# A change to a kernel

A Trainium2 kernel in Tile for eight cores. Each change is traced through the code before it is run; then its result is given, and at the end why.

## The inputs

From the reference program:

~~~python
D_MODEL = 1024
BATCH = 1
SEQ = 512
DEPTH = 1
N_META = 16
BLOCK_Q = 128
DIFF_HEADS = 8
DIFF_HEAD_DIM = 64
DIFF_V_DIM = 2 * DIFF_HEAD_DIM
DIFF_QK = DIFF_HEADS * 2 * DIFF_HEAD_DIM
DIFF_WIDTH = DIFF_HEADS * DIFF_V_DIM
SB_HEADS = 16
SB_HEAD_DIM = 64
SB_WIDTH = SB_HEADS * SB_HEAD_DIM
IN_SIZES = [DIFF_QK, DIFF_QK, DIFF_WIDTH, DIFF_WIDTH,
            SB_WIDTH, SB_WIDTH, SB_WIDTH, SB_WIDTH,
            D_MODEL, D_MODEL]
IN_OFFSETS = [int(v) for v in np.cumsum(IN_SIZES)[:-1]]
N_IN = int(sum(IN_SIZES))
DN_ALPHA = (2.0 * DEPTH) ** 0.25
DN_BETA = (8.0 * DEPTH) ** -0.25
LN_EPS = 1e-5
RMS_EPS = 1e-5
kernel_name = 'hybrid_diffattn_stickbreaking_gated_merge'
_drawn_inputs = setup_float32
def setup_float32(seed: int = 0) -> dict:
    key = jax.random.key(0)
    ks = jax.random.split(key, 14)
    f32 = jnp.float32
    x = jax.random.normal(ks[0], (BATCH, SEQ, D_MODEL), f32)
    meta_tokens = jax.random.normal(ks[1], (N_META, D_MODEL), f32)
    emb_ln_g = 1.0 + 0.02 * jax.random.normal(ks[2], (D_MODEL,), f32)
    emb_ln_b = 0.02 * jax.random.normal(ks[3], (D_MODEL,), f32)
    col_scale = np.concatenate([np.full((n,), DN_BETA if i in (2, 6) else 1.0, np.float32)
                                for i, n in enumerate(IN_SIZES)])
    w_in = jax.random.normal(ks[4], (DEPTH, D_MODEL, N_IN), f32) * (D_MODEL ** -0.5) * jnp.asarray(col_scale)
    b_gate = 0.01 * jax.random.normal(ks[5], (DEPTH, 2, D_MODEL), f32)
    diff_lambda = 0.1 * jax.random.normal(ks[6], (DEPTH, 4, DIFF_HEAD_DIM), f32)
    diff_subln_g = 1.0 + 0.02 * jax.random.normal(ks[7], (DEPTH, DIFF_V_DIM), f32)
    w_br_diff = jax.random.normal(ks[8], (DEPTH, DIFF_WIDTH, D_MODEL), f32) * (DIFF_WIDTH ** -0.5) * DN_BETA
    w_br_sb = jax.random.normal(ks[9], (DEPTH, SB_WIDTH, D_MODEL), f32) * (SB_WIDTH ** -0.5) * DN_BETA
    w_out = jax.random.normal(ks[10], (DEPTH, D_MODEL, D_MODEL), f32) * (D_MODEL ** -0.5) * DN_BETA
    ln_g = 1.0 + 0.02 * jax.random.normal(ks[11], (DEPTH, D_MODEL), f32)
    ln_b = 0.02 * jax.random.normal(ks[12], (DEPTH, D_MODEL), f32)
    return {'x': x, 'meta_tokens': meta_tokens, 'emb_ln_g': emb_ln_g, 'emb_ln_b': emb_ln_b,
            'w_in': w_in, 'b_gate': b_gate, 'diff_lambda': diff_lambda, 'diff_subln_g': diff_subln_g,
            'w_br_diff': w_br_diff, 'w_br_sb': w_br_sb, 'w_out': w_out, 'ln_g': ln_g, 'ln_b': ln_b}
def setup_float32(seed=0):
    import zlib
    import numpy as np
    out = dict(_drawn_inputs(seed))
    spreads = {}
    factors = {'meta_tokens': 4.293,
     'emb_ln_g': 2.765,
     'emb_ln_b': 2.734,
     'b_gate': 34.679,
     'diff_lambda': 5.519,
     'diff_subln_g': 34.807,
     'ln_g': 7.984,
     'ln_b': 8.168}
    for name, (base, spread) in spreads.items():
        noise = np.random.default_rng([zlib.crc32(name.encode()), seed]).standard_normal(out[name].shape)
        drawn = base * np.exp(spread * noise) if base else spread * noise
        out[name] = __import__('jax').numpy.asarray(drawn.astype(out[name].dtype))
    for name, factor in factors.items():
        out[name] = (out[name] * factor).astype(out[name].dtype)
    return out
def setup_inputs():
    return {k: jnp.asarray(v).astype(jnp.bfloat16) for k, v in setup_float32(0).items()}
~~~

## The kernel

This version passes the check below. Lines that stand in the diff are not repeated here, as marked.

~~~python
import numpy as np
import ml_dtypes
from concourse import mybir, bass
AF = mybir.ActivationFunctionType
ALU = mybir.AluOpType
bf = mybir.dt.bfloat16
f32 = mybir.dt.float32
f32r = mybir.dt.float32r
EPS = 1e-5
ALPHA = 2.0 ** 0.25
NEG = -1e30
GROUPS = [list(range(8))]
Q0 = [max(0, 128 * j - 16) for j in range(5)]
NC = [512 - q for q in Q0]
OFF = [0, 512, 912, 1184, 1328]
def input_shard_spec():
    return {}
def _consts():
    p = np.arange(128)
    ident = np.eye(128, dtype=np.float32)
    negtri = -(p[:, None] >= p[None, :]).astype(np.float32)
    c = np.arange(144)
    mask = np.where(p[:, None] < c[None, :], 0.0, NEG).astype(np.float32)
    grp = 0.125 * (p[:, None] // 8 == p[None, :] // 8).astype(np.float32)
    blob = np.concatenate([ident, negtri, mask, grp], axis=1).astype(ml_dtypes.bfloat16)
    same = (p[:, None] % 64 == p[None, :] % 64).astype(np.float32)
    sign = np.where(p < 64, 0.5, -0.5).astype(np.float32)
    fold = np.concatenate([0.5 * same, same * sign[:, None], ident], axis=1).astype(np.float32)
    slopes = 2.0 ** (-8.0 * np.arange(1, 9) / 8)
    alibi = (slopes[:, None] * np.arange(528)[None, :]).astype(np.float32)
    return blob, fold, alibi
def kernel(tc, ins, outs):
    nc = tc.nc
    out = outs[0]
    x = ins["x"]
    pid = nc.partition_id()
    blob_h, fold_h, alibi_h = _consts()
    blob_d = nc.inline_tensor(blob_h, name="cblob")
    fold_d = nc.inline_tensor(fold_h, name="cfold")
    alibi_d = nc.inline_tensor(alibi_h, name="calibi")
    import contextlib
    es = contextlib.ExitStack()
    ET = mybir.EngineType
# ... lines 44 to 51 stand in the diff
        def ptb():
            return pp.tile([128, 1024], bf, name="p")
        xt = [sb.tile([128, 1024], bf, name=f"x{j}") for j in range(4)]
# ... lines 55 to 63 stand in the diff
        nc.scalar.dma_start(out=blob[:], in_=blob_d[:, :])
        nc.scalar.dma_start(out=rows[0:8, :], in_=ins["emb_ln_g"].rearrange("(k p) -> k p", p=128))
        ident = blob[:, 0:128]
        maskneg = blob[:, 256:400]
        wv_ = ins["w_in"][0].rearrange("(k p) (b c) -> p k b c", p=128, b=10)
        wblk = {}
        def load_w(b):
            t = sb.tile([128, 8, 128], bf, name=f"w{b}")
            nc.sync.dma_start(out=t[:], in_=wv_[:, :, b, bass.ds(pid * 128, 128)])
            wblk[b] = t
        load_w(4)
        nc.sync.dma_start(out=rows[8:16, :], in_=ins["emb_ln_b"].rearrange("(k p) -> k p", p=128))
        nc.sync.dma_start(out=rows[16:17, :], in_=ins["diff_subln_g"][:, :])
        nc.sync.dma_start(out=rows[17:19, :], in_=ins["b_gate"][0, :, bass.ds(pid * 128, 128)])
        load_w(5)
        load_w(0)
        load_w(1)
        wvt = sb.tile([128, 8, 2, 128], bf, name="wvt")
        nc.sync.dma_start(out=wvt[:, :, 1, :], in_=wv_[:, :, 6, bass.ds(pid * 128, 128)])
        nc.sync.dma_start(out=wvt[:, :, 0, :], in_=wv_[:, :, 2, bass.ds(pid * 128, 128)])
        Bt = sb.tile([128, 528], f32, name="Bt")
# ... lines 85 to 101 stand in the diff
        rowg = {}
        for nm in ("emb_ln_g", "emb_ln_b", "ln_g", "ln_b"):
            rowg[nm] = sb.tile([128, 512], bf, name="r" + nm)
        for h in range(2):
            hs = slice(64 * h, 64 * h + 64)
            cs = slice(512 * h, 512 * h + 512)
            nc.sync.dma_start(out=xr[hs, :], in_=x[0, bass.ds(pid * 64, 64), cs])
# ... lines 109 to 114 stand in the diff
        mhalf = sb.tile([128, 1], f32, name="mhalf")
        m1 = sb.tile([128, 128], f32, name="m1")
        grp = sb.tile([128, 128], f32, name="grp")
        negtri = sb.tile([128, 128], f32r, name="negtri")
        negones = sb.tile([128, 128], f32r, name="negones")
        def rsqrt_pool(dst, src, n=128, neg=False):
            e = sm.tile([128, 1], f32, name="rsq")
            nc.gpsimd.tensor_scalar(e[:n], src, -1.0 if neg else 1.0, EPS, op0=ALU.mult, op1=ALU.add)
# ... lines 123 to 135 stand in the diff
                st = sm.tile([128, 2, 6], f32, name="st")
                nc.vector.bn_stats(st[:, 0, :], xt[j][:, 0:512])
                nc.vector.bn_stats(st[:, 1, :], xt[j][:, 512:1024])
                mv = sm.tile([128, 2], f32, name="mv")
                nc.vector.bn_aggr(mv[:], st[:].rearrange("p a b -> p (a b)"))
                mean[j] = mv[:, 0:1]
                rstd[j] = sm.tile([128, 1], f32, name="rs")
                rsqrt_pool(rstd[j][:], mv[:, 1:2])
            asum = {}
            def stats_act(j):
                asum[j] = sm.tile([128, 2], f32, name="as")
                nc.scalar.activation(junk[:], xt[j][:], AF.Identity, scale=1.0 / 1024, accum_out=asum[j][:, 0:1])
                nc.scalar.activation(junk[:], xt[j][:], AF.Square, scale=1.0 / 32, accum_out=asum[j][:, 1:2])
            def stats_fin(j):
                m2 = asum[j]
                nv = sm.tile([128, 1], f32, name="nv")
                nc.vector.scalar_tensor_tensor(nv[:], m2[:, 0:1], m2[:, 0:1], m2[:, 1:2], op0=ALU.mult, op1=ALU.subtract)
                mean[j] = m2[:, 0:1]
                rstd[j] = sm.tile([128, 1], f32, name="rs")
                rsqrt_pool(rstd[j][:], nv[:], neg=True)
            xh = {}
            def apply(j):
# ... lines 158 to 225 stand in the diff
                        nc.tensor.matmul(dst_ps[:, d:d + c1 - c0], lhsT=w[:, k, :], rhs=hT[:, k, c0:c1], start=(k == 0), stop=(k == 7))
            QA, QB, QF = (16, 256, 0), (256, 528, 240), (16, 528, 0)
            KA, KB, KF, KC = (0, 256, 0), (256, 512, 256), (0, 512, 0), (512, 528, 0)
# ... lines 229 to 310 stand in the diff
        sem = dict(zip(list(ex) + ["oa"], cc.sems))
        inc = {}
        def send(nm, src):
# ... lines 314 to 431 stand in the diff
            mv = sm.tile([128, 2], f32, name="fmv")
            nc.vector.bn_aggr(mv[:], st[:])
            ps = pt()
            nc.tensor.matmul(ps[:, 0:2], lhsT=fold[:, 0:128], rhs=mv[:], start=True, stop=True)
            nc.tensor.matmul(ps[:, 2:3], lhsT=fold[:, 128:256], rhs=mv[:, 0:1], start=True, stop=True)
            md = sm.tile([128, 3], f32, name="fmd")
            nc.vector.tensor_copy(md[:], ps[:, 0:3])
            vv = sm.tile([128, 1], f32, name="fvv")
            nc.vector.scalar_tensor_tensor(vv[:], md[:, 2:3], md[:, 2:3], md[:, 1:2], op0=ALU.mult, op1=ALU.add)
# ... lines 441 to 454 stand in the diff
            p = pt()
            for cb in range(4):
                for R in range(8):
                    nc.tensor.matmul(p[:, 64 * cb:64 * cb + 64], lhsT=w[:, R, 512 * half + 128 * cb:512 * half + 128 * cb + 128], rhs=YA[:, R, :],
                                     start=(R == 0), stop=(R == 7))
            return p[:, 0:256]
        recv("ys")
# ... lines 462 to 470 stand in the diff
        for half in range(2):
            p = branch(wtail["w_br_diff"], ex["yd"], half)
            nc.vector.tensor_tensor(mdm[:, half, :], p, ex["md"][:, 4 * half:4 * half + 4, :].rearrange("p a b -> p (a b)"), op=ALU.mult)
            nc.vector.tensor_tensor(mg[:, 4 * half:4 * half + 4, :].rearrange("p a b -> p (a b)"), mdm[:, half, :], ms[:, half, :], op=ALU.add)
        for k in range(8):
            for h in range(2):
                nc.tensor.matmul(po[64 * h:64 * h + 64, :], lhsT=mg[:, k, :], rhs=wtail["w_out"][:, k, 512 * h:512 * h + 512],
                                 start=False, stop=(k == 7), skip_group_check=True)
        md, rs = fold_stats(po[:])
        zg = sb.tile([128, 512], f32, name="zg")
        nc.vector.scalar_tensor_tensor(zg[:], po[:], md[:, 0:1], rowg["ln_g"][:], op0=ALU.subtract, op1=ALU.mult)
        ob = sb.tile([128, 512], bf, name="ob")
        nc.vector.scalar_tensor_tensor(ob[:], zg[:], rs[:], rowg["ln_b"][:], op0=ALU.mult, op1=ALU.add)
        n = cc.remote_dma_broadcast_einops(oa[:], ob[:], remote_sem=sem["oa"], repeat="R p f -> S p R f")
        cc.wait_inc(sem["oa"], n, acquire=[oa[:]])
        ov = out[0].rearrange("(R r) (h c) -> h r R c", r=64, h=2)
        nc.sync.dma_start(out=ov[0], in_=oa[0:64])
        nc.scalar.dma_start(out=ov[1], in_=oa[64:128])
~~~

## The check

Each version is built for the chip and then run in the instruction-level simulator with its race detector on. The run must end, and the outputs must be finite and agree with the reference within bounds. A version can fail by a data race, a semaphore race, a deadlock, NaN or inf, wrong values, a read of memory that it has not written, or a refusal by the build. The simulator fills memory that was never written with NaN and refuses most reads of bytes that still belong to an earlier tile. Tile gives a tile its slot at its first write; tiles of one tag take their slots in the order in which the code first writes them, while other ready work may be reordered; a deadlock over slots is found when the kernel is built. The race detector takes semaphore waits and drains, with what follows from them, as order. Queue order serves between TensorE's matmuls and transposes, except in the row-tile case below; on another engine it does not order a compute instruction's write after an earlier compute instruction's read, whatever the distance. It also counts as data races, when nothing orders them, two engines on one PSUM bank and 32-partition quadrant, reads included; two matmuls from different row tiles of one tiling mode into one bank and quadrant; and two Pool instructions in which different Q7 cores both read or both write the same 16 partitions, the cores being counted from each operand's start partition. A wait on an engine's compute instruction covers its earlier compute instructions. Most reads of SBUF or PSUM bytes last written under another tensor's name are refused, padding included.

## Change 1, to the kernel above

~~~diff
--- before.py
+++ after.py
@@ -44,8 +44,8 @@
     with es:
         es.enter_context(nc.allow_non_contiguous_dma(reason="column blocks"))
         sb = es.enter_context(tc.sbuf_pool(name="sb", bufs=1))
-        wk = es.enter_context(tc.sbuf_pool(name="wk", bufs=2))
-        sm = es.enter_context(tc.sbuf_pool(name="sm", bufs=6))
+        wk = es.enter_context(tc.sbuf_pool(name="wk", bufs=3))
+        sm = es.enter_context(tc.sbuf_pool(name="sm", bufs=8))
         pp = es.enter_context(tc.psum_pool(name="pp", bufs=8))
         def pt():
             return pp.tile([128, 512], f32, name="p")
@@ -55,9 +55,9 @@
         x4 = sb.tile([128, 128], bf, name="x4")
         blob = sb.tile([128, 528], bf, name="blob")
         rows = sb.tile([19, 128], bf, name="rows")
-        nc.sync.dma_start(out=xt[0][0:16, :], in_=ins["meta_tokens"][:, :])
-        nc.sync.dma_start(out=xt[0][16:128, :], in_=x[0, 0:112, :])
-        nc.scalar.dma_start(out=xt[1][:, :], in_=x[0, 112:240, :])
+        nc.sync.dma_start(out=xt[1][:, :], in_=x[0, 112:240, :])
+        nc.scalar.dma_start(out=xt[0][0:16, :], in_=ins["meta_tokens"][:, :])
+        nc.scalar.dma_start(out=xt[0][16:128, :], in_=x[0, 0:112, :])
         nc.sync.dma_start(out=xt[2][:, :], in_=x[0, 240:368, :])
         nc.scalar.dma_start(out=xt[3][:, :], in_=x[0, 368:496, :])
         nc.sync.dma_start(out=x4[:], in_=x[0, 496:512, :].rearrange("r (k p) -> (r k) p", p=128))
@@ -85,17 +85,8 @@
         nc.sync.dma_start(out=Bt[:], in_=alibi_d[bass.ds(pid, 1), :].to_broadcast([128, 528]))
         lp = sb.tile([128, 4, 64], bf, name="lp")
         nc.sync.dma_start(out=lp[:], in_=ins["diff_lambda"][0:1].to_broadcast([128, 4, 64]))
-        for b in (7, 3, 8, 9):
-            load_w(b)
-        wtail = {}
-        for nm in ("w_br_sb", "w_br_diff", "w_out"):
-            t = sb.tile([128, 8, 1024], bf, name="t" + nm)
-            wtail[nm] = t
-        def load_tail(nm):
-            src = ins[nm][0].rearrange("(k p) c -> p k c", p=128)
-            for hh in range(2):
-                nc.sync.dma_start(out=wtail[nm][:, 4 * hh:4 * hh + 4, :], in_=src[:, 4 * hh:4 * hh + 4, :])
-        load_tail("w_br_sb")
+        load_w(3)
+        load_w(7)
         fold = sb.tile([128, 384], f32, name="fold")
         nc.sync.dma_start(out=fold[:], in_=fold_d[:, :])
         xr = sb.tile([128, 512], bf, name="xr")
@@ -109,6 +100,17 @@
             for nm in rowg:
                 v = ins[nm] if len(ins[nm].shape) == 1 else ins[nm][0]
                 nc.sync.dma_start(out=rowg[nm][hs, :], in_=v[cs].partition_broadcast(64))
+        load_w(8)
+        load_w(9)
+        wtail = {}
+        for nm in ("w_br_sb", "w_br_diff", "w_out"):
+            t = sb.tile([128, 8, 1024], bf, name="t" + nm)
+            wtail[nm] = t
+        def load_tail(nm):
+            src = ins[nm][0].rearrange("(k p) c -> p k c", p=128)
+            for hh in range(2):
+                nc.sync.dma_start(out=wtail[nm][:, 4 * hh:4 * hh + 4, :], in_=src[:, 4 * hh:4 * hh + 4, :])
+        load_tail("w_br_sb")
         load_tail("w_br_diff")
         load_tail("w_out")
         hT = sb.tile([128, 8, 528], bf, name="hT")
@@ -123,13 +125,14 @@
             nc.gpsimd.tensor_tensor(dst, e[:n], mhalf[:n], op=ALU.pow)
         warm = sb.tile([128, 512], bf, name="warm")
         nc.vector.memset(warm[:], 0.0)
-        with tc.manual_schedule(engines={ET.DVE, ET.Activation, ET.Pool, ET.PE}):
+        wact = sb.tile([128, 1], bf, name="wact")
+        es.enter_context(tc.manual_schedule(engines={ET.DVE, ET.Activation, ET.Pool, ET.PE}))
+        if True:
             nc.gpsimd.memset(mhalf[:], -0.5)
             nc.gpsimd.memset(m1[:], -1.0)
             nc.gpsimd.tensor_copy(negones[:], m1[:])
+            nc.scalar.activation(wact[:], warm[:, 0:1], AF.Softplus)
             wp = pt()
-            for i in range(8):
-                nc.tensor.matmul(wp[:], lhsT=warm[:, 0:128], rhs=warm[:], start=True, stop=True)
             mean, rstd = {}, {}
             junk = sb.tile([128, 1024], bf, name="junk")
             def stats_dve(j):
@@ -158,68 +161,74 @@
                 xh[j] = sb.tile([128, 1024], bf, name=f"xh{j}")
                 nc.vector.tensor_scalar(xh[j][:], xt[j][:], mean[j], rstd[j][:], op0=ALU.subtract, op1=ALU.mult)
             tp = {}
+            BK = [(0, 0), (1, 0), (0, 1), (1, 1), (0, 2), (1, 2), (0, 3), (2, 0)]
+            def warmup(n):
+                for _ in range(n):
+                    nc.tensor.matmul(wp[:], lhsT=warm[:, 0:128], rhs=warm[:], start=True, stop=True)
             def transp(j):
                 g = j // 2
                 if g not in tp:
-                    tp[g] = (ptb(), ptb())
+                    tp[g] = (ptb(), ptb(), ptb())
                 for k in range(8):
-                    o = 256 * (k % 4) + 128 * (j % 2)
-                    nc.tensor.transpose(tp[g][k // 4][:, o:o + 128], xh[j][:, 128 * k:128 * k + 128], ident)
-            def evac(g, k, act):
-                src = tp[g][k // 4][:, 256 * (k % 4):256 * (k % 4) + 256]
+                    b, o = BK[k]
+                    o = 256 * o + 128 * (j % 2)
+                    nc.tensor.transpose(tp[g][b][:, o:o + 128], xh[j][:, 128 * k:128 * k + 128], ident)
+            def evac(g, k):
+                b, o = BK[k]
+                src = tp[g][b][:, 256 * o:256 * o + 256]
                 dst = hT[:, k, 256 * g:256 * g + 256]
-                if act:
+                if b == 1:
                     nc.scalar.activation(dst, src, AF.Identity, bias=cols[:, 8 + k:9 + k], scale=cols[:, k:k + 1])
                 else:
                     nc.vector.tensor_scalar(dst, src, cols[:, k:k + 1], cols[:, 8 + k:9 + k], op0=ALU.mult, op1=ALU.add)
-            stats_dve(0)
-            stats_act(1)
+            warmup(15)
+            stats_act(0)
+            stats_dve(1)
             stats_dve(2)
+            apply(1)
+            transp(1)
+            warmup(3)
             nc.gpsimd.tensor_copy(grp[:], blob[:, 400:528])
-            stats_fin(1)
-            apply(0)
-            transp(0)
+            stats_dve(3)
+            stats_fin(0)
+            apply(2)
+            transp(2)
+            warmup(1)
             st4 = sm.tile([128, 6], f32, name="st4")
             nc.vector.bn_stats(st4[:], x4[:])
             mv4 = sm.tile([128, 2], f32, name="mv4")
             nc.vector.bn_aggr(mv4[:], st4[:])
+            apply(0)
+            transp(0)
             nc.vector.scalar_tensor_tensor(mv4[:, 1:2], mv4[:, 0:1], mv4[:, 0:1], mv4[:, 1:2], op0=ALU.mult, op1=ALU.add)
             ps4 = pt()
             nc.tensor.matmul(ps4[:, 0:2], lhsT=grp[:], rhs=mv4[:], start=True, stop=True)
             rowp = ptb()
             nc.tensor.transpose(rowp[:, 0:19], rows[:, :], ident[:19, :19])
-            apply(1)
             cols = sb.tile([128, 19], f32, name="cols")
             nc.vector.tensor_copy(cols[:], rowp[:, 0:19])
-            transp(1)
-            stats_act(3)
+            apply(3)
+            transp(3)
+            warmup(3)
+            for k in range(8):
+                evac(0, k)
             m4 = sm.tile([128, 2], f32, name="m4")
             nc.vector.tensor_copy(m4[:], ps4[:, 0:2])
             nv4 = sm.tile([128, 1], f32, name="nv4")
             nc.vector.scalar_tensor_tensor(nv4[:], m4[:, 0:1], m4[:, 0:1], m4[:, 1:2], op0=ALU.mult, op1=ALU.subtract)
             rs4 = sm.tile([128, 1], f32, name="rs4")
             rsqrt_pool(rs4[:], nv4[:], neg=True)
-            apply(2)
-            transp(2)
-            stats_fin(3)
-            for k in (0, 2):
-                evac(0, k, False)
-                evac(0, k + 1, True)
+            for k in range(8):
+                evac(1, k)
             xh4 = sb.tile([128, 128], bf, name="xh4")
             nc.vector.tensor_scalar(xh4[:], x4[:], m4[:, 0:1], rs4[:], op0=ALU.subtract, op1=ALU.mult)
             tp4 = ptb()
-            nc.tensor.transpose(tp4[:, 0:128], xh4[:], ident)
-            apply(3)
-            transp(3)
-            for k in (4, 6):
-                evac(0, k, False)
-                evac(0, k + 1, True)
             t4 = sb.tile([128, 16, 8], f32, name="t4")
-            nc.vector.tensor_tensor(t4[:], tp4[:, 0:128].rearrange("p (r k) -> p r k", k=8), cols[:, 0:8].unsqueeze(1).to_broadcast([128, 16, 8]), op=ALU.mult)
-            nc.vector.tensor_tensor(hT[:, :, 512:528].rearrange("p k r -> p r k"), t4[:], cols[:, 8:16].unsqueeze(1).to_broadcast([128, 16, 8]), op=ALU.add)
+            def last_rows():
+                nc.tensor.transpose(tp4[:, 0:128], xh4[:], ident)
+                nc.vector.tensor_tensor(t4[:], tp4[:, 0:128].rearrange("p (r k) -> p r k", k=8), cols[:, 0:8].unsqueeze(1).to_broadcast([128, 16, 8]), op=ALU.mult)
+                nc.vector.tensor_tensor(hT[:, :, 512:528].rearrange("p k r -> p r k"), t4[:], cols[:, 8:16].unsqueeze(1).to_broadcast([128, 16, 8]), op=ALU.add)
             nc.gpsimd.tensor_copy(negtri[:], blob[:, 128:256])
-            for k in range(8):
-                evac(1, k, k % 2 == 1)
             def projT(w, pieces, dst_ps):
                 for (c0, c1, d) in pieces:
                     for k in range(8):
@@ -229,82 +238,70 @@
             pq, pk, pk2 = pt(), pt(), pt()
             projT(wblk[4], [QA], pq)
             projT(wblk[5], [KA], pk)
+            last_rows()
+            projT(wblk[5], [KB], pk)
             projT(wblk[4], [QB], pq)
-            projT(wblk[5], [KB], pk)
             projT(wblk[5], [KC], pk2)
         qs = sb.tile([128, 512], f32r, name="qs")
         ks = sb.tile([128, 640], f32r, name="ks")
-        nc.gpsimd.memset(m1[:, 0:112], 0.0)
-        nc.gpsimd.tensor_copy(ks[:, 528:640], m1[:, 0:112])
+        nc.gpsimd.tensor_scalar(ks[:, 528:640], m1[:, 0:112], 0.0, None, op0=ALU.mult)
+        nc.vector.tensor_copy(ks[:, 0:512], pk[:])
         nc.scalar.activation(qs[:], pq[:], AF.Copy, scale=0.125)
-        nc.vector.tensor_copy(ks[:, 0:512], pk[:])
         nc.vector.tensor_copy(ks[:, 512:528], pk2[:, 0:16])
-        zt = [[pt() for _ in range(2)] for _ in range(3)]
-        def zcols(j, h, c0=0, c1=None):
-            c1 = NC[j] if c1 is None else c1
-            base = OFF[j] - OFF[2] if j >= 2 else 0
-            return zt[min(j, 2)][h][:, base + c0:base + c1]
-        for js in ((2, 3, 4), (1,), (0,)):
-            for j in js:
-                for h in range(2):
-                    hs = slice(64 * h, 64 * h + 64)
-                    nc.tensor.matmul(zcols(j, h), lhsT=ks[hs, 128 * j:128 * j + 128], rhs=qs[hs, Q0[j]:512],
-                                     start=(j <= 2), stop=False, skip_group_check=True)
-            for j in js:
-                for h in range(2):
-                    if j == 0:
-                        nc.tensor.matmul(zcols(0, h, 0, 128), lhsT=ident, rhs=maskneg[:, 16:144], start=False, stop=False, skip_group_check=True)
-                    else:
-                        n = min(144, NC[j])
-                        nc.tensor.matmul(zcols(j, h, 0, n), lhsT=ident, rhs=maskneg[:, 0:n], start=False, stop=False, skip_group_check=True)
-        spt = sb.tile([128, 2, 1344], f32r, name="spt")
-        SO, SN = [0, 512, 912], [512, 400, 432]
-        for i in (2, 1, 0):
-            for h in range(2):
-                nc.scalar.activation(spt[:, h, SO[i]:SO[i] + SN[i]], zt[i][h][:, 0:SN[i]], AF.Softplus)
+        nc.gpsimd.affine_select(out=Bt[:, 384:528], in_=Bt[:, 384:528], pattern=[[-1, 144]],
+                                compare_op=ALU.is_ge, fill=NEG, base=16, channel_multiplier=1)
+        identr = sb.tile([128, 128], f32r, name="identr")
+        nc.gpsimd.tensor_copy(identr[:], ident)
         qd = sb.tile([128, 512], f32r, name="qd")
         kd = sb.tile([128, 528], f32r, name="kd")
         pq = pt()
         projT(wblk[0], [QF], pq)
         nc.vector.tensor_scalar(qd[:], pq[:], 0.125, None, op0=ALU.mult)
+        zt = [[None, None] for _ in range(3)]
+        def zcols(j, h, c0=0, c1=None):
+            c1 = NC[j] if c1 is None else c1
+            base = OFF[j] - OFF[2] if j >= 2 else 0
+            return zt[min(j, 2)][h][:, base + c0:base + c1]
+        spt = sb.tile([128, 2, 1344], f32r, name="spt")
+        aT = sb.tile([128, 2, 1344], bf, name="aT")
+        SO, SN, JS = [0, 512, 912], [512, 400, 432], [(0,), (1,), (2, 3, 4)]
+        for i in (2, 1, 0):
+            zt[i] = [pt(), pt()]
+            for j in JS[i]:
+                for h in range(2):
+                    hs = slice(64 * h, 64 * h + 64)
+                    nc.tensor.matmul(zcols(j, h), lhsT=ks[hs, 128 * j:128 * j + 128], rhs=qs[hs, Q0[j]:512],
+                                     start=(j <= 2), stop=False, skip_group_check=True)
+            for j in JS[i]:
+                for h in range(2):
+                    m = maskneg[:, 16:144] if j == 0 else maskneg[:, 0:min(144, NC[j])]
+                    nc.tensor.matmul(zcols(j, h, 0, m.shape[1]), lhsT=ident, rhs=m, start=False, stop=False, skip_group_check=True)
+            for h in range(2):
+                nc.scalar.activation(spt[:, h, SO[i]:SO[i] + SN[i]], zt[i][h][:, 0:SN[i]], AF.Softplus)
         pk = pt()
         projT(wblk[1], [KF], pk)
         nc.vector.tensor_copy(kd[:, 0:512], pk[:])
         pk2 = pt()
         projT(wblk[1], [KC], pk2)
         nc.vector.tensor_copy(kd[:, 512:528], pk2[:, 0:16])
-        for j in (4, 3, 2, 1, 0):
-            for h in range(2):
-                nc.tensor.matmul(zcols(j, h), lhsT=negtri[:], rhs=spt[:, h, OFF[j]:OFF[j] + NC[j]], start=False, stop=(j == 4), skip_group_check=True)
-                for jj in range(j + 1, 5):
+        def prefix(i):
+            mm = [(negtri, j, j) for j in JS[i]] + [(negones, j, jj) for j in JS[i] for jj in range(j + 1, 5)]
+            for n_, (w, j, jj) in enumerate(mm):
+                for h in range(2):
                     d = Q0[jj] - Q0[j]
-                    nc.tensor.matmul(zcols(j, h, d, d + NC[jj]), lhsT=negones[:], rhs=spt[:, h, OFF[jj]:OFF[jj] + NC[jj]],
-                                     start=False, stop=(jj == 4), skip_group_check=True)
-        aT = sb.tile([128, 2, 1344], bf, name="aT")
-        for i in (2, 1, 0):
+                    nc.tensor.matmul(zcols(j, h, d, d + NC[jj]), lhsT=w[:], rhs=spt[:, h, OFF[jj]:OFF[jj] + NC[jj]],
+                                     start=False, stop=(n_ == len(mm) - 1), skip_group_check=True)
             for h in range(2):
                 nc.scalar.activation(aT[:, h, SO[i]:SO[i] + SN[i]], zt[i][h][:, 0:SN[i]], AF.Exp)
         vt = sb.tile([128, 5, 256], bf, name="vt")
         vd, vs = vt[:, :, 0:128], vt[:, :, 128:256]
-        for j in range(5):
+        def values(j):
             n = 128 if j < 4 else 16
             p = pt()
             for k in range(8):
                 nc.tensor.matmul(p[:n, 0:256], lhsT=hT[:, k, 128 * j:128 * j + n], rhs=wvt[:, k, :, :].rearrange("p a b -> p (a b)"),
                                  start=(k == 0), stop=(k == 7))
             nc.vector.tensor_copy(vt[:n, j, :], p[:n, 0:256])
-        nc.gpsimd.affine_select(out=Bt[:, 384:528], in_=Bt[:, 384:528], pattern=[[-1, 144]],
-                                compare_op=ALU.is_ge, fill=NEG, base=16, channel_multiplier=1)
-        lpp = sb.tile([128, 2, 64], f32, name="lpp")
-        nc.vector.tensor_tensor(lpp[:, 0, :], lp[:, 0, :], lp[:, 1, :], op=ALU.mult)
-        nc.vector.tensor_tensor(lpp[:, 1, :], lp[:, 2, :], lp[:, 3, :], op=ALU.mult)
-        lps = sb.tile([128, 2], f32, name="lps")
-        nc.vector.reduce_sum(lps[:], lpp[:], axis=mybir.AxisListType.X)
-        lpe = sb.tile([128, 2], f32, name="lpe")
-        nc.scalar.activation(lpe[:], lps[:], AF.Exp)
-        nlam = sb.tile([128, 1], f32, name="nlam")
-        nc.vector.tensor_tensor(nlam[:], lpe[:, 1:2], lpe[:, 0:1], op=ALU.subtract)
-        nc.vector.tensor_scalar(nlam[:], nlam[:], -0.2, None, op0=ALU.add)
         ex = {nm: sb.tile([128, 8, 64], bf, name="x" + nm) for nm in ("ys", "md", "ms", "yd")}
         oa = sb.tile([128, 8, 512], bf, name="oa")
         cc = es.enter_context(tc.collective(replica_groups=GROUPS, shared_outs=[t[:] for t in ex.values()] + [oa[:]], sems=5))
@@ -314,118 +311,6 @@
             inc[nm] = cc.remote_dma_broadcast_einops(ex[nm][:], src[:].rearrange("p (s f) -> p s f", s=8), remote_sem=sem[nm], rearrange="R p S f -> S p R f")
         def recv(nm):
             cc.wait_inc(sem[nm], inc[nm], acquire=[ex[nm][:]])
-        E = {}
-        def scores(i):
-            L = 144 + 128 * i
-            qsl = slice(128 * i, 128 * i + 128)
-            lo = max(0, L - 512)
-            S = [pt(), pt()]
-            if lo:
-                S0 = [pt(), pt()]
-                for c in range(2):
-                    nc.tensor.matmul(S0[c][:, 0:16], lhsT=qd[64 * c:64 * c + 64, qsl], rhs=kd[64 * c:64 * c + 64, 0:lo], start=True, stop=True)
-            for c in range(2):
-                nc.tensor.matmul(S[c][:, 0:L - lo], lhsT=qd[64 * c:64 * c + 64, qsl], rhs=kd[64 * c:64 * c + 64, lo:L], start=True, stop=True)
-            P, dg = [], []
-            for c in range(2):
-                E = wk.tile([128, 528], f32, name=f"E{c}")
-                nm = sm.tile([128, 1], f32, name="nm")
-                init = 3.0e38
-                if lo:
-                    nm0 = sm.tile([128, 1], f32, name="nm0")
-                    nc.vector.tensor_tensor_reduce(out=E[:, 0:lo], in0=S0[c][:, 0:16], in1=Bt[:, 528 - L:528 - L + lo], scale=-1.0, scalar=init,
-                                                   op0=ALU.add, op1=ALU.min, accum_out=nm0[:])
-                    init = nm0[:]
-                nc.vector.tensor_tensor_reduce(out=E[:, lo:L], in0=S[c][:, 0:L - lo], in1=Bt[:, 528 - L + lo:528], scale=-1.0, scalar=init,
-                                               op0=ALU.add, op1=ALU.min, accum_out=nm[:])
-                Pc = wk.tile([128, 528], bf, name=f"P{c}")
-                ss = sm.tile([128, 1], f32, name="ss")
-                nc.scalar.activation(Pc[:, 0:L], E[:, 0:L], AF.Exp, bias=nm[:], scale=-1.0, accum_out=ss[:])
-                r = sm.tile([128, 1], f32, name="r")
-                nc.vector.reciprocal(r[:], ss[:])
-                d = wk.tile([128, 128], bf, name=f"dg{c}")
-                if c == 0:
-                    nc.vector.tensor_scalar(d[:], ident, r[:], None, op0=ALU.mult)
-                else:
-                    nc.vector.tensor_scalar(d[:], ident, r[:], nlam[:], op0=ALU.mult, op1=ALU.mult)
-                P.append(Pc)
-                dg.append(d)
-            return P, dg
-        YdT = sb.tile([128, 512], bf, name="YdT")
-        def softmax_out(i, P, dg, g2d):
-            qsl = slice(128 * i, 128 * i + 128)
-            nt = i + 2
-            AT = wk.tile([128, 640], bf, name="AT")
-            at = pt()
-            y = pt()
-            for j in range(nt):
-                n = 128 if j < nt - 1 else 16
-                o = at[:n, 128 * j:128 * j + 128] if j < nt - 1 else y[:n, 128:256]
-                for c in range(2):
-                    nc.tensor.matmul(o, lhsT=P[c][:, 128 * j:128 * j + n], rhs=dg[c][:], start=(c == 0), stop=(c == 1))
-            w = 128 * (nt - 1)
-            nc.vector.tensor_copy(AT[:, 0:w], at[:, 0:w])
-            nc.scalar.copy(AT[:16, w:w + 128], y[:16, 128:256])
-            for j in range(nt):
-                n = 128 if j < nt - 1 else 16
-                nc.tensor.matmul(y[:, 0:128], lhsT=AT[:n, 128 * j:128 * j + 128], rhs=vd[:n, j, :], start=(j == 0), stop=(j == nt - 1))
-            jk = wk.tile([128, 128], bf, name="jk")
-            ssq = sm.tile([128, 1], f32, name="ssq")
-            nc.scalar.activation(jk[:], y[:, 0:128], AF.Square, scale=128.0 ** -0.5, accum_out=ssq[:])
-            rr = sm.tile([128, 1], f32, name="rr")
-            rsqrt_pool(rr[:], ssq[:])
-            yn = wk.tile([128, 128], bf, name="yn")
-            nc.vector.tensor_scalar(yn[:], y[:, 0:128], rr[:], None, op0=ALU.mult)
-            yt = ptb()
-            nc.tensor.transpose(yt[:, 0:128], yn[:], ident)
-            nc.vector.tensor_tensor(YdT[:, qsl], yt[:, 0:128], g2d[:, qsl], op=ALU.mult)
-        def tanh_of(b, bias=None):
-            p = pt()
-            projT(wblk[b], [QF], p)
-            th = wk.tile([128, 512], f32, name="th")
-            if bias is None:
-                nc.scalar.activation(th[:], p[:], AF.Tanh, scale=0.5)
-            else:
-                nc.scalar.activation(th[:], p[:], AF.Tanh, bias=bias, scale=0.5)
-            return p, th
-        def silu2(b, name):
-            p, th = tanh_of(b)
-            t = sb.tile([128, 512], bf, name=name)
-            nc.vector.scalar_tensor_tensor(t[:], th[:], 1.0, p[:], op0=ALU.add, op1=ALU.mult)
-            return t
-        order = (3, 2, 1, 0)
-        sc = {}
-        sc[3] = scores(3)
-        sc[2] = scores(2)
-        g2d0 = silu2(3, "g2d0")
-        sg4 = sb.tile([128, 1], f32, name="sg4")
-        nc.vector.tensor_scalar(sg4[:], cols[:, 16:17], 0.4, None, op0=ALU.mult)
-        g2d = sb.tile([128, 512], bf, name="g2d")
-        nc.vector.tensor_scalar(g2d[:], g2d0[:], sg4[:], None, op0=ALU.mult)
-        softmax_out(3, *sc[3], g2d)
-        sc[1] = scores(1)
-        softmax_out(2, *sc[2], g2d)
-        sc[0] = scores(0)
-        softmax_out(1, *sc[1], g2d)
-        softmax_out(0, *sc[0], g2d)
-        send("yd", YdT)
-        g2s = silu2(7, "g2s")
-        yp = pt()
-        for j in range(5):
-            n = 128 if j < 4 else 16
-            for h in range(2):
-                nc.tensor.matmul(yp[64 * h:64 * h + 64, Q0[j]:512], lhsT=vs[:n, j, 64 * h:64 * h + 64],
-                                 rhs=aT[:n, h, OFF[j]:OFF[j] + NC[j]], start=(j == 0), stop=(j == 4), skip_group_check=True)
-        YsT = sb.tile([128, 512], bf, name="YsT")
-        nc.vector.scalar_tensor_tensor(YsT[:], yp[:], 0.5, g2s[:], op0=ALU.mult, op1=ALU.mult)
-        send("ys", YsT)
-        hb = sb.tile([128, 2], f32, name="hb")
-        nc.vector.tensor_scalar(hb[:], cols[:, 17:19], 0.5, None, op0=ALU.mult)
-        for t_, (nm, b) in enumerate((("md", 8), ("ms", 9))):
-            p, th = tanh_of(b, bias=hb[:, t_:t_ + 1])
-            sgm = sb.tile([128, 512], bf, name=f"sg{t_}")
-            nc.vector.tensor_scalar(sgm[:], th[:], 0.5, 0.5, op0=ALU.mult, op1=ALU.add)
-            send(nm, sgm)
         def fold_stats(src):
             st = sm.tile([128, 6], f32, name="fst")
             nc.vector.bn_stats(st[:], src)
@@ -441,14 +326,155 @@
             rs = sm.tile([128, 1], f32, name="frs")
             rsqrt_pool(rs[:], vv[:])
             return md, rs
+        Sx, Ex, nmx, Px, ssx, dgx, ATx, yx, rrx = ({} for _ in range(9))
+        def S_mm(i):
+            L = 144 + 128 * i
+            qsl = slice(128 * i, 128 * i + 128)
+            lo = max(0, L - 512)
+            S0 = [pt(), pt()] if lo else None
+            S = [pt(), pt()]
+            if lo:
+                for c in range(2):
+                    nc.tensor.matmul(S0[c][:, 0:16], lhsT=qd[64 * c:64 * c + 64, qsl], rhs=kd[64 * c:64 * c + 64, 0:lo], start=True, stop=True)
+            for c in range(2):
+                nc.tensor.matmul(S[c][:, 0:L - lo], lhsT=qd[64 * c:64 * c + 64, qsl], rhs=kd[64 * c:64 * c + 64, lo:L], start=True, stop=True)
+            for c in range(2):
+                E = wk.tile([128, 528], f32, name=f"E{c}")
+                nm = sm.tile([128, 1], f32, name="nm")
+                init = 3.0e38
+                if lo:
+                    nm0 = sm.tile([128, 1], f32, name="nm0")
+                    nc.vector.tensor_tensor_reduce(out=E[:, 0:lo], in0=S0[c][:, 0:16], in1=Bt[:, 528 - L:528 - L + lo], scale=-1.0, scalar=init,
+                                                   op0=ALU.add, op1=ALU.min, accum_out=nm0[:])
+                    init = nm0[:]
+                nc.vector.tensor_tensor_reduce(out=E[:, lo:L], in0=S[c][:, 0:L - lo], in1=Bt[:, 528 - L + lo:528], scale=-1.0, scalar=init,
+                                               op0=ALU.add, op1=ALU.min, accum_out=nm[:])
+                Px[i, c] = wk.tile([128, 528], bf, name=f"P{c}")
+                ssx[i, c] = sm.tile([128, 1], f32, name="ss")
+                nc.scalar.activation(Px[i, c][:, 0:L], E[:, 0:L], AF.Exp, bias=nm[:], scale=-1.0, accum_out=ssx[i, c][:])
+        def dg(i):
+            for c in range(2):
+                r = sm.tile([128, 1], f32, name="r")
+                nc.vector.reciprocal(r[:], ssx[i, c][:])
+                dgx[i, c] = wk.tile([128, 128], bf, name=f"dg{c}")
+                if c == 0:
+                    nc.vector.tensor_scalar(dgx[i, c][:], ident, r[:], None, op0=ALU.mult)
+                else:
+                    nc.vector.tensor_scalar(dgx[i, c][:], ident, r[:], nlam[:], op0=ALU.mult, op1=ALU.mult)
+        def C(i):
+            nt = i + 2
+            ATx[i] = AT = wk.tile([128, 640], bf, name="AT")
+            at = pt()
+            yx[i] = y = pt()
+            for j in range(nt):
+                n = 128 if j < nt - 1 else 16
+                o = at[:n, 128 * j:128 * j + 128] if j < nt - 1 else y[:n, 128:256]
+                for c in range(2):
+                    nc.tensor.matmul(o, lhsT=Px[i, c][:, 128 * j:128 * j + n], rhs=dgx[i, c][:], start=(c == 0), stop=(c == 1))
+            w = 128 * (nt - 1)
+            nc.vector.tensor_copy(AT[:, 0:w], at[:, 0:w])
+            nc.scalar.copy(AT[:16, w:w + 128], y[:16, 128:256])
+        def AV(i):
+            nt = i + 2
+            y = yx[i]
+            for j in range(nt):
+                n = 128 if j < nt - 1 else 16
+                nc.tensor.matmul(y[:, 0:128], lhsT=ATx[i][:n, 128 * j:128 * j + 128], rhs=vd[:n, j, :], start=(j == 0), stop=(j == nt - 1))
+            jk = wk.tile([128, 128], bf, name="jk")
+            ssq = sm.tile([128, 1], f32, name="ssq")
+            nc.scalar.activation(jk[:], y[:, 0:128], AF.Square, scale=128.0 ** -0.5, accum_out=ssq[:])
+            rrx[i] = sm.tile([128, 1], f32, name="rr")
+            rsqrt_pool(rrx[i][:], ssq[:])
+        YdT = sb.tile([128, 512], bf, name="YdT")
+        def T(i):
+            qsl = slice(128 * i, 128 * i + 128)
+            yn = wk.tile([128, 128], bf, name="yn")
+            nc.vector.tensor_scalar(yn[:], yx[i][:, 0:128], rrx[i][:], None, op0=ALU.mult)
+            yt = ptb()
+            nc.tensor.transpose(yt[:, 0:128], yn[:], ident)
+            nc.vector.tensor_tensor(YdT[:, qsl], yt[:, 0:128], g2d[:, qsl], op=ALU.mult)
+        def tanh_of(b, bias=None):
+            p = pt()
+            projT(wblk[b], [QF], p)
+            th = wk.tile([128, 512], f32, name="th")
+            if bias is None:
+                nc.scalar.activation(th[:], p[:], AF.Tanh, scale=0.5)
+            else:
+                nc.scalar.activation(th[:], p[:], AF.Tanh, bias=bias, scale=0.5)
+            return p, th
+        sgm = {}
+        def m_gate(t_, nm, b):
+            p, th = tanh_of(b, bias=hb[:, t_:t_ + 1])
+            sgm[nm] = sb.tile([128, 512], bf, name=f"sg{t_}")
+            nc.vector.tensor_scalar(sgm[nm][:], th[:], 0.5, 0.5, op0=ALU.mult, op1=ALU.add)
+        lpp = sb.tile([128, 2, 64], f32, name="lpp")
+        nc.vector.tensor_tensor(lpp[:, 0, :], lp[:, 0, :], lp[:, 1, :], op=ALU.mult)
+        nc.vector.tensor_tensor(lpp[:, 1, :], lp[:, 2, :], lp[:, 3, :], op=ALU.mult)
+        lps = sb.tile([128, 2], f32, name="lps")
+        nc.vector.reduce_sum(lps[:], lpp[:], axis=mybir.AxisListType.X)
+        sg4 = sb.tile([128, 1], f32, name="sg4")
+        hb = sb.tile([128, 2], f32, name="hb")
+        nc.vector.tensor_scalar(sg4[:], cols[:, 16:17], 0.4, None, op0=ALU.mult)
+        nc.vector.tensor_scalar(hb[:], cols[:, 17:19], 0.5, None, op0=ALU.mult)
+        prefix(2)
+        prefix(1)
+        values(0)
+        prefix(0)
+        lpe = sb.tile([128, 2], f32, name="lpe")
+        nc.scalar.activation(lpe[:], lps[:], AF.Exp)
+        nlam = sb.tile([128, 1], f32, name="nlam")
+        nc.vector.tensor_tensor(nlam[:], lpe[:, 1:2], lpe[:, 0:1], op=ALU.subtract)
+        nc.vector.tensor_scalar(nlam[:], nlam[:], -0.2, None, op0=ALU.add)
+        values(1)
+        values(2)
+        S_mm(3)
+        values(3)
+        S_mm(2)
+        values(4)
+        p, th = tanh_of(3)
+        g2d0 = sb.tile([128, 512], bf, name="g2d0")
+        g2d = sb.tile([128, 512], bf, name="g2d")
+        dg(3)
+        C(3)
+        nc.vector.scalar_tensor_tensor(g2d0[:], th[:], 1.0, p[:], op0=ALU.add, op1=ALU.mult)
+        nc.vector.tensor_scalar(g2d[:], g2d0[:], sg4[:], None, op0=ALU.mult)
+        dg(2)
+        S_mm(1)
+        yp = pt()
+        for j in range(5):
+            n = 128 if j < 4 else 16
+            for h in range(2):
+                nc.tensor.matmul(yp[64 * h:64 * h + 64, Q0[j]:512], lhsT=vs[:n, j, 64 * h:64 * h + 64],
+                                 rhs=aT[:n, h, OFF[j]:OFF[j] + NC[j]], start=(j == 0), stop=(j == 4), skip_group_check=True)
+        AV(3)
+        C(2)
+        p, th = tanh_of(7)
+        T(3)
+        AV(2)
+        dg(1)
+        g2s = sb.tile([128, 512], bf, name="g2s")
+        nc.vector.scalar_tensor_tensor(g2s[:], th[:], 1.0, p[:], op0=ALU.add, op1=ALU.mult)
+        YsT = sb.tile([128, 512], bf, name="YsT")
+        nc.vector.scalar_tensor_tensor(YsT[:], yp[:], 0.5, g2s[:], op0=ALU.mult, op1=ALU.mult)
+        send("ys", YsT)
+        C(1)
+        S_mm(0)
+        m_gate(0, "md", 8)
+        send("md", sgm["md"])
+        T(2)
+        AV(1)
+        dg(0)
+        C(0)
+        m_gate(1, "ms", 9)
+        send("ms", sgm["ms"])
+        T(1)
+        AV(0)
         md, rs = fold_stats(xr[:])
         hr = sb.tile([128, 512], f32, name="hr")
         hrr = sb.tile([128, 512], f32r, name="hrr")
         nc.vector.scalar_tensor_tensor(hr[:], xr[:], md[:, 0:1], rowg["emb_ln_g"][:], op0=ALU.subtract, op1=ALU.mult)
         nc.vector.scalar_tensor_tensor(hr[:], hr[:], rs[:], rowg["emb_ln_b"][:], op0=ALU.mult, op1=ALU.add)
         nc.vector.tensor_scalar(hrr[:], hr[:], ALPHA, None, op0=ALU.mult)
-        identr = sb.tile([128, 128], f32r, name="identr")
-        nc.gpsimd.tensor_copy(identr[:], ident)
         po = pt()
         nc.tensor.matmul(po[:], lhsT=identr[:], rhs=hrr[:], start=True, stop=False, skip_group_check=True)
         def branch(w, YA, half):
@@ -462,9 +488,13 @@
         recv("md")
         recv("ms")
         ms = sb.tile([128, 2, 256], bf, name="ms")
-        for half in range(2):
+        def branch_s(half):
             p = branch(wtail["w_br_sb"], ex["ys"], half)
             nc.vector.tensor_tensor(ms[:, half, :], p, ex["ms"][:, 4 * half:4 * half + 4, :].rearrange("p a b -> p (a b)"), op=ALU.mult)
+        branch_s(0)
+        T(0)
+        send("yd", YdT)
+        branch_s(1)
         recv("yd")
         mg = sb.tile([128, 8, 64], bf, name="mg")
         mdm = sb.tile([128, 2, 256], bf, name="mdm")
~~~

### Trace

1. The hunks, in order.
 - Pools: `wk` goes from 2 to 3 buffers and `sm` from 6 to 8. `pp` stays at 8.
 - The loads of `xt[0]` and `xt[1]` swap queues. The `load_w(3)`, `load_w(7)`, `load_w(8)`, `load_w(9)` and tail loads move.
 - `manual_schedule` over DVE, Activation, Pool and PE is entered on `es`, so it covers the rest of the kernel. `wact` is new, with a Softplus that touches only `warm`.
 - `wp` gets its matmuls from `warmup(n)`, called at four places. `tp[g]` grows from two PSUM tiles to three, placed by `BK`.
 - The statistics, transposes, `ps4`, `rowp`, `cols` and evacuations are reordered. `last_rows` is deferred.
 - `ks` padding now comes from a Pool `tensor_scalar`. `affine_select` on `Bt` and `identr` move earlier.
 - `zt` tiles are created per group. `prefix` and `values` become functions.
 - Attention is split into `S_mm`, `dg`, `C`, `AV` and `T`, interleaved by hand. The sends come in the order ys, md, ms, yd.
 - `branch_s(0)` runs before `T(0)` and `send("yd", YdT)`.

2. Loads. `xt[0]` rows 0:16 and 16:128 are still both written, and `xt[1]` is written whole from `x[0, 112:240, :]`. All eight weight blocks 4, 5, 0, 1, 3, 7, 8, 9 are still loaded, and `wtail` is created before each `load_tail`. Closed: every byte keeps its writer and name.

3. SBUF space. One more `wk` buffer costs E 2·2112 + P 2·1056 + dg 2·256 + AT 1280 + jk 256 + yn 256 + th 2048 = 10688 bytes per partition. The large tiles are the tails at 49152, the weights at 16384, `spt` at 10752, and `hT`, `xh`, `oa` and `xt` at about 8 KiB each. The total, this growth included, still stays below about 208 KiB.

4. New small operands. The Softplus on `warm[:, 0:1]` follows `nc.vector.memset(warm[:], 0.0)`, so its input is written. `nc.gpsimd.tensor_scalar(ks[:, 528:640], m1[:, 0:112], 0.0, ...)` reads m1 = -1 and writes -0.0, finite, 112 columns for 528 to 640, with both operands in SBUF. The Trainium skill bars the Pool engine from PSUM. Closed.

5. PSUM slots at the start. `pt()` is `[128, 512]` f32 = 2048 bytes and `ptb()` is `[128, 1024]` bf = 2048 bytes. Both say `name="p"`, so they share one tag with 8 slots. The Trainium skill's PSUM page gives 8 banks of 2 KiB per partition, so no ninth exists. Question: are there ever nine live tiles? First writes on PE, in code order:
 - `warmup(15)`: `wp`, live 1.
 - `transp(1)`: g = 0. `BK` holds b = 0 for k = 0, 2, 4, 6, b = 1 for k = 1, 3, 5, and b = 2 for k = 7, so all three tiles are written. Live 4.
 - `warmup(3)`: `wp` again.
 - `transp(2)`: g = 1, three more tiles, live 7. `warmup(1)` uses `wp` again.
 - `transp(0)`: g = 0, no new tile.
 - `nc.tensor.matmul(ps4[:, 0:2], ...)`: `ps4`, live 8.
 - `nc.tensor.transpose(rowp[:, 0:19], ...)`: `rowp` asks for a ninth slot.

6. Which of the eight can be released before `rowp` is written? Each is tested against its last access.
 - `wp`: the third `warmup(3)` call site stands after `transp(3)`, behind `rowp` on PE. Under the manual order PE cannot reach it first, so `wp` stays held.
 - `tp[0]`, three tiles: the last reads are `evac(0, k)`, whose scale and bias are `cols[:, k:k + 1]` and `cols[:, 8 + k:9 + k]`. `cols` is written by `nc.vector.tensor_copy(cols[:], rowp[:, 0:19])`, so these reads need `rowp`.
 - `tp[1]`, three tiles: `transp(3)` is behind `rowp` on PE, and `evac(1, k)` needs `cols` too.
 - `ps4`: its reader is `nc.vector.tensor_copy(m4[:], ps4[:, 0:2])`, on DVE behind the `cols` copy and the DVE share of `evac(0, k)`, both of which need `rowp`.
 No slot comes free: the transpose into `rowp` waits on releases that all lie behind itself.

7. Could any reordering break the cycle? The six `tp` tiles depend on `rowp` by data, in any order. Only `wp` and `ps4` are held by order alone: the `m4` copy needs just `ps4`, and the last warmups need just `warm`. `es.enter_context(tc.manual_schedule(engines={ET.DVE, ET.Activation, ET.Pool, ET.PE}))` names both DVE and PE, and the other-ready-work freedom does not reach engines scheduled by hand. If that context were looser than its name, the `m4` copy could move up and free one bank. That is the remaining doubt.

8. Does the count agree with the version before? There `wp` ends after its eight matmuls and `tp[g]` is a pair. At `rowp` the tiles are two of `tp[0]`, `ps4` and `rowp`, with `wp` releasable: at most five. The old block had room, and the new one goes over by one.

9. The later PSUM sections, briefly. The six `zt` tiles with `pk` and `pk2` make 8, and `pq` is released by the `qd` copy before them. `prefix(2)` then frees two through its Exp reads before `values(0)` asks for one. `S_mm(3)` takes four tiles, after `zt` has drained. No second overflow appears by that count.

10. `T(0)` and the exchange. `T(0)` writes `YdT[:, 0:128]` before `send("yd", YdT)`, and `T(3)`, `T(2)` and `T(1)` come earlier, so the whole tile is written before it leaves. `recv("yd")` follows the send. Semaphores stay one per name, through `sem[nm]`. `g2d` is written before `T(3)`, and `nlam` before `dg(3)`. Closed.

11. Forecast. The sharpest fault is the ninth PSUM tile at `rowp`: three `tp` tiles for each of two groups, `wp` kept alive by a later `warmup(3)`, and `ps4` read behind `cols`, against 8 slots. It is met in the opening block, before any value is computed from it, and follows from the fixed orders of PE and DVE. The expected failure is a slot deadlock found at build.

Verdict before the run: it deadlocks (chance of passing: 7 in 100).

### Result

The version deadlocked.

~~~text
concourse.bass_interp.DeadlockException: Deadlock detected!
Tile p_296 (needed by I-297, InstMatmult from kernel.py::207) is waiting for a slot of tag 'p' (without tag= or offset=, a tile's tag is its name) of pool 'pp' (bufs=8); all of that tag's slots are held by p_195, p_235, p_236, p_237, p_267, p_268, p_269, p_294.
If the tiles on a line above must be live at the same time, raise bufs= for their tag or give some of them another tag.
Core 0, ins I-299, InstTensorCopy from kernel.py::209 deadlocked waiting for instruction I-297, InstMatmult from kernel.py::207 to complete in instruction I-299
Core 0, ins I-301, InstTensorScalarPtr from kernel.py::162 deadlocked waiting for instruction I-299, InstTensorCopy from kernel.py::209 to start in instruction I-301
Core 0, ins I-302, InstMatmult from kernel.py::175 deadlocked waiting for instruction I-301, InstTensorScalarPtr from kernel.py::162 to complete in instruction I-302
Core 0, ins I-302, InstMatmult from kernel.py::175 deadlocked waiting for instruction I-297, InstMatmult from kernel.py::207 to start in instruction I-302
Core 0, ins I-303, InstMatmult from kernel.py::175 deadlocked waiting for instruction I-301, InstTensorScalarPtr from kernel.py::162 to complete in instruction I-303
Core 0, ins I-303, InstMatmult from kernel.py::175 deadlocked waiting for instruction I-302, InstMatmult from kernel.py::175 to start in instruction I-303
Core 0, ins I-304, InstMatmult from kernel.py::175 deadlocked waiting for instruction I-302, InstMatmult from kernel.py::175 to start in instruction I-304
Core 0, ins I-305, InstMatmult from kernel.py::175 deadlocked waiting for instruction I-301, InstTensorSc
~~~

## Trying a fix

Steps 5 and 6 found it: p_296 is rowp, written by I-297; I-299 is the cols copy. Holders are p_195 (wp), p_235 to p_237 (tp[0]), p_267 to p_269 (tp[1]) and p_294 (ps4). Writing ps4 after the cols copy supplies the slot and keeps every bank split.

~~~diff
--- before.py
+++ after.py
@@ -202,10 +202,10 @@
             transp(0)
             nc.vector.scalar_tensor_tensor(mv4[:, 1:2], mv4[:, 0:1], mv4[:, 0:1], mv4[:, 1:2], op0=ALU.mult, op1=ALU.add)
-            ps4 = pt()
-            nc.tensor.matmul(ps4[:, 0:2], lhsT=grp[:], rhs=mv4[:], start=True, stop=True)
             rowp = ptb()
             nc.tensor.transpose(rowp[:, 0:19], rows[:, :], ident[:19, :19])
             cols = sb.tile([128, 19], f32, name="cols")
             nc.vector.tensor_copy(cols[:], rowp[:, 0:19])
+            ps4 = pt()
+            nc.tensor.matmul(ps4[:, 0:2], lhsT=grp[:], rhs=mv4[:], start=True, stop=True)
             apply(3)
             transp(3)
~~~

At rowp the live tiles are wp, six tp tiles and rowp: eight. The cols copy frees one, and ps4 takes it, still before the m4 copy on DVE. Before pq, the slots of wp, tp[0] and ps4 can all come free. No space is added. Later counts stay at or below eight with releases ahead of each request. The remaining risk is a fault in the hand-ordered attention or exchange that the early deadlock hid. Chance of passing: 82 in 100.

The patched version passed the check.

The run confirms that taking `rowp` before `ps4` breaks the slot cycle and that the check finds no second fault behind it; it was not run on a chip. The patch cures the fault. It gives up the early `ps4` matmul, which now waits for the `cols` copy, and keeps the third `tp` tile and every warmup. Another place is the `warmup(3)` after `transp(3)`: without it `wp` would be free by then, but no run tested that.

## Why change 1 failed

Without `tag=` or `offset=`, tiles of one name in one pool share their tag's `bufs` slots, and a slot returns only after its tile's last access. An engine scheduled by hand cannot bring that access forward. Before the change only two tiles of `tp[0]` were open at this point, `wp` had no later matmul, and at most five tiles met.

On a chip. The build stops while the instructions are being ordered, so no program exists and nothing reaches a chip.

The trace in hindsight. The forecast was right, and by the real cause. Steps 5 and 6 decided it.

Step 6 has one slip: it speaks of a third `warmup(3)` call site, but the code has two, and the one after `transp(3)` is the second of them and the fourth `warmup` call. Its release test does not depend on that count.

Step 7's doubt, whether the manual order might let the `m4` copy move up, is settled by the deadlock: nothing freed a slot. Steps 9 and 10 found no second fault; the patched version, which differs only in the place of `ps4` and its matmul, bears that out.

To carry over. When a change raises the number of live tiles of one tag, keeps one alive longer or fixes the engine order by hand, list the live tiles at each first write. For each, ask whether its last access, read or write, waits by data or by the fixed order on the tile now asking for a slot. The build deadlocks if all the slots are held by tiles for which the answer is yes.
